# A change to a kernel

A Trainium2 kernel in Tile. Each change is traced through the code before it is run; then its result is given, and at the end why.

## The inputs

From the reference program:

~~~python
D_MODEL = 1024
BATCH = 1
SEQ = 512
DEPTH = 1
POOL_WINDOWS = (2, 4, 8, 16)
N_POOL_GROUPS = len(POOL_WINDOWS)
POOL_WIDTH = D_MODEL // 2
POOL_GROUP = POOL_WIDTH // N_POOL_GROUPS
N_HEADS = 4
HEAD_DIM = D_MODEL // 16
V_HEAD_DIM = 2 * HEAD_DIM
QK_WIDTH = N_HEADS * 2 * HEAD_DIM
ATTN_WIDTH = N_HEADS * V_HEAD_DIM
Q_BLOCK = 128
OFF_POOL = 0
OFF_Q = OFF_POOL + POOL_WIDTH
OFF_K = OFF_Q + QK_WIDTH
OFF_V = OFF_K + QK_WIDTH
OFF_GP = OFF_V + ATTN_WIDTH
OFF_GA = OFF_GP + D_MODEL
IN_WIDTH = OFF_GA + D_MODEL
N_GROUPS = 4
EXPERTS_PER_GROUP = 8
N_EXPERTS = N_GROUPS * EXPERTS_PER_GROUP
TOP_K = 2
D_EXPERT = D_MODEL // 2
ROW_BLOCK = 512
EPS = 1e-6
kernel_name = "hybrid_pool_diffattn_hmoe_block"
_drawn_inputs = setup_inputs
def setup_inputs(seed: int = 0) -> dict:
    key = jax.random.key(seed)
    ks = jax.random.split(key, 24)
    f32 = jnp.float32
    nrm = lambda k, shape, fan: jax.random.normal(k, shape, f32) * (fan ** -0.5)
    gain = lambda k, shape: 1.0 + 0.02 * jax.random.normal(k, shape, f32)
    L = DEPTH
    return {
        "x": jax.random.normal(ks[0], (BATCH, SEQ, D_MODEL), f32),
        "norm1_g": gain(ks[1], (L, D_MODEL)),
        "w_in": nrm(ks[2], (L, D_MODEL, IN_WIDTH), D_MODEL),
        "pool_w": nrm(ks[3], (L, N_POOL_GROUPS, POOL_GROUP, POOL_GROUP), POOL_GROUP),
        "pool_scale": gain(ks[4], (L, POOL_WIDTH)),
        "w_pool_up": nrm(ks[5], (L, POOL_WIDTH, D_MODEL), POOL_WIDTH),
        "q_norm_g": gain(ks[6], (L, HEAD_DIM)),
        "k_norm_g": gain(ks[7], (L, HEAD_DIM)),
        "lambda_q1": 0.1 * jax.random.normal(ks[8], (L, HEAD_DIM), f32),
        "lambda_k1": 0.1 * jax.random.normal(ks[9], (L, HEAD_DIM), f32),
        "lambda_q2": 0.1 * jax.random.normal(ks[10], (L, HEAD_DIM), f32),
        "lambda_k2": 0.1 * jax.random.normal(ks[11], (L, HEAD_DIM), f32),
        "subln_g": gain(ks[12], (L, V_HEAD_DIM)),
        "w_attn_up": nrm(ks[13], (L, ATTN_WIDTH, D_MODEL), ATTN_WIDTH),
        "w_out": nrm(ks[14], (L, D_MODEL, D_MODEL), D_MODEL),
        "norm2_g": gain(ks[15], (L, D_MODEL)),
        "w_router_group": nrm(ks[16], (L, D_MODEL, N_GROUPS), D_MODEL),
        "b_router_group": 0.01 * jax.random.normal(ks[17], (L, N_GROUPS), f32),
        "w_router_expert": nrm(ks[18], (L, D_MODEL, N_EXPERTS), D_MODEL),
        "b_router_expert": 0.01 * jax.random.normal(ks[19], (L, N_EXPERTS), f32),
        "w_expert_gate": nrm(ks[20], (L, N_EXPERTS, D_MODEL, D_EXPERT), D_MODEL),
        "w_expert_up": nrm(ks[21], (L, N_EXPERTS, D_MODEL, D_EXPERT), D_MODEL),
        "w_expert_down": nrm(ks[22], (L, N_EXPERTS, D_EXPERT, D_MODEL), D_EXPERT),
    }
def setup_inputs(seed=0):
    import zlib
    import numpy as np
    out = dict(_drawn_inputs(seed))
    spreads = {}
    factors = {'pool_scale': 11.037,
     'q_norm_g': 3.502,
     'k_norm_g': 5.683,
     'lambda_k1': 8.0,
     'lambda_q2': 8.0,
     'subln_g': 11.306,
     'b_router_group': 20.548,
     'b_router_expert': 16.386,
     'norm2_g': 4.089}
    for name, (base, spread) in spreads.items():
        noise = np.random.default_rng([zlib.crc32(name.encode()), seed]).standard_normal(out[name].shape)
        drawn = base * np.exp(spread * noise) if base else spread * noise
        out[name] = __import__('jax').numpy.asarray(drawn.astype(out[name].dtype))
    for name, factor in factors.items():
        out[name] = (out[name] * factor).astype(out[name].dtype)
    return out
~~~

## The kernel

This version passes the check below. Parts that the changes do not touch are left out, as marked.

~~~python
import math
from contextlib import ExitStack
import concourse.bass as bass
import concourse.tile as tile
from concourse import mybir
from concourse.bass import ds
from concourse._compat import with_exitstack
F32 = mybir.dt.float32
F32R = mybir.dt.float32r
BF16 = mybir.dt.bfloat16
I32 = mybir.dt.int32
AF = mybir.ActivationFunctionType
OP = mybir.AluOpType
AX = mybir.AxisListType
ET = mybir.EngineType
SEQ, D = 512, 1024
NT, ND = SEQ // 128, D // 128
H, HD = 4, 64
POOL_W = (2, 4, 8, 16)
OFF_POOL, OFF_Q, OFF_K, OFF_V, OFF_GP, OFF_GA = 0, 512, 1024, 1536, 2048, 3072
NG, EPG, NE = 4, 8, 32
DE = 512
CAP = 64
NOV = 16
EPS = 1e-6
LAM_INIT = 0.8 - 0.6 * math.exp(-0.3 * 0)
NEG = -1.0e30
NBIG = 21
NSM = 9
LEAD = 6
@with_exitstack
def hybrid_block_kernel(
    ctx: ExitStack,
    tc: tile.TileContext,
    x: bass.AP,
    norm1_g: bass.AP,
    w_in: bass.AP,
    pool_w: bass.AP,
# ... lines 39 to 58 left out
):
# ... lines 60 to 64 left out
    const = ctx.enter_context(tc.tile_pool(name="const", bufs=1))
    tiny = ctx.enter_context(tc.tile_pool(name="tiny", bufs=3))
    big = ctx.enter_context(tc.tile_pool(name="big", bufs=NBIG))
    sm = ctx.enter_context(tc.tile_pool(name="sm", bufs=NSM))
    psum = ctx.enter_context(tc.tile_pool(name="psum", bufs=8, space=bass.MemoryType.PSUM))
    ctx.enter_context(tc.manual_schedule())
    names = iter(range(10 ** 6))
    def S(shape, dt=F32, name="s"):
        return big.tile(shape, dt, tag="S", name=f"{name}{next(names)}")
    def T(name="t"):
        return sm.tile([128, 528], F32, tag="T", name=f"{name}{next(names)}")
    def bank(name="b", shape=(128, 512)):
        return psum.tile(list(shape), F32, tag="B", name=f"{name}{next(names)}")
    def small(shape, tag, dt=F32, bufs=3):
        return tiny.tile(shape, dt, tag=tag, name=f"{tag}{next(names)}", bufs=bufs)
    mm = nc.tensor.matmul
    tt = nc.vector.tensor_tensor
    ts = nc.vector.tensor_scalar
    stt = nc.vector.scalar_tensor_tensor
    def f(ap):
        return ap.bitcast(F32)
    xt = [S([128, 2, D], name="x") for _ in range(2)]
    def x_tile(t):
        return xt[t // 2][:, t % 2, :]
    def load_x(t):
        nc.sync.dma_start(x_tile(t), x_rows[t * 128:(t + 1) * 128, :])
    def bcast(ap, n):
        return bass.AP(tensor=ap.tensor, offset=ap.offset, ap=[[0, 128], [1, n]])
    pieces = []
    for c0 in (OFF_Q, OFF_K, OFF_V, OFF_POOL, OFF_GP, OFF_GP + 512, OFF_GA):
# ... lines 95 to 97 left out
    N_GEMM = len(pieces)
# ... lines 99 to 101 left out
    def stage_to(n):
        while n_loaded[0] < min(n, len(pieces)):
            i = n_loaded[0]
            w, k0, c0 = pieces[i]
            if c0 is None:
                st = S([128, 2, D], name="w")
                nc.sync.dma_start(st, w[k0 * 128:(k0 + 2) * 128, :].rearrange("(k p) c -> p k c", p=128))
            else:
                st = S([128, 4, 512], name="w")
                nc.sync.dma_start(st, w[k0 * 128:(k0 + 4) * 128, c0:c0 + 512].rearrange("(k p) c -> p k c", p=128))
            staged[i] = st
            n_loaded[0] += 1
    def split_to(n):
        while n_split[0] < min(n, 4 * len(pieces)):
            i, c = divmod(n_split[0], 4)
            wide = pieces[i][2] is None
            if c == 0:
                stage_to(i + 1)
                shape = [128, 2, D] if wide else [128, 4, 512]
                ready[i] = (S(shape, F32R, name="wh"), S(shape, F32R, name="wl"))
            hi, lo = ready[i]
            if wide:
                k, hf = divmod(c, 2)
                cs = slice(hf * 512, (hf + 1) * 512)
                src, hi, lo = staged[i][:, k, cs], hi[:, k, cs], lo[:, k, cs]
            else:
                src, hi, lo = staged[i][:, c, :], hi[:, c, :], lo[:, c, :]
            nc.scalar.copy(hi, src)
            tt(lo, src, f(hi), op=OP.subtract)
            if c == 3:
                del staged[i]
                stage_to(i + 3)
            n_split[0] += 1
# ... lines 135 to 141 left out
    jp = const.tile([128, 128], F32, name="jp")
    nc.gpsimd.iota(jp, pattern=[[1, 128]], base=0, channel_multiplier=-1, allow_small_or_imprecise_dtypes=True)
    ident = const.tile([128, 128], F32, name="ident")
    ts(ident, jp, 0.0, None, op0=OP.is_equal)
    mhalf = const.tile([128, 8], F32, name="mhalf")
    nc.gpsimd.memset(mhalf, -0.5)
    def rsqrt(r, ms):
        nc.gpsimd.tensor_tensor(r, ms, mhalf[:, :ms.shape[-1]], op=OP.pow)
    qk_g = const.tile([128, 2], F32, name="qk_g")
    lam_v = const.tile([128, 4, HD], F32, name="lam_v")
    cols = const.tile([128, 8], F32, name="cols")
    wgrp = S([128, 4, 4, 128], name="wgrp")
    wr = const.tile([128, ND, NG + NE], F32, name="wr")
    br = const.tile([128, NG + NE], F32, name="br")
# ... lines 156 to 168 left out
    g2c = const.tile([128, ND], F32, name="g2c")
# ... lines 170 to 173 left out
    rc = const.tile([128, 16], F32, name="rc")
    neglam = const.tile([128, 1], F32, name="neglam")
    dist = T("dist")[:, :SEQ]
    nc.gpsimd.iota(dist, pattern=[[-1, SEQ]], base=SEQ - 128, channel_multiplier=1,
                   allow_small_or_imprecise_dtypes=True)
    nc.gpsimd.affine_select(dist, dist, pattern=[[-1, SEQ]], base=SEQ - 128, channel_multiplier=1,
                            compare_op=OP.is_ge, fill=-NEG)
    nc.gpsimd.iota(rc, pattern=[[1, 16]], base=1, channel_multiplier=0, allow_small_or_imprecise_dtypes=True)
    def late_consts():
        for h in range(H):
            ts(bias4[:, h, :], dist, -(2.0 ** (-8.0 * (h + 1) / H)), None, op0=OP.mult)
        nc.vector.reciprocal(rc, rc)
        tt(wr, wr, g2c[:, :, None].to_broadcast([128, ND, NG + NE]), op=OP.mult)
        ts(qk_g[:, 0:1], qk_g[:, 0:1], HD ** -0.5, None, op0=OP.mult)
        ts(cols[:, 4:5], cols[:, 4:5], 1.0 - LAM_INIT, None, op0=OP.mult)
        lsum = const.tile([128, 2], F32, name="lsum")
        lscr = const.tile([128, HD], F32, name="lscr")
        for i in range(2):
            stt(lscr, lam_v[:, 2 * i, :], 1.0, lam_v[:, 2 * i + 1, :], op0=OP.mult, op1=OP.mult,
                accum_out=lsum[:, i:i + 1])
        nc.scalar.activation(lsum, lsum, AF.Exp)
        stt(neglam, lsum[:, 1:2], -LAM_INIT, lsum[:, 0:1], op0=OP.add, op1=OP.subtract)
    hT = [(S([128, 4, SEQ], F32R, name="hTh"), S([128, 4, SEQ], F32R, name="hTl")) for _ in range(2)]
    rst = const.tile([128, NT], F32, name="rst")
    def h_norm(t):
        xn = S([128, 2, D], name="xn")
        ss = small([128, 1], "ss")
        nc.scalar.activation(xn[:, 1, :], x_tile(t), AF.Square, accum_out=ss)
        ms = small([128, 1], "ms")
        ts(ms, ss, 1.0 / D, EPS, op0=OP.mult, op1=OP.add)
        rsqrt(rst[:, t:t + 1], ms)
        stt(xn[:, 0, :], x_tile(t), rst[:, t:t + 1], g1, op0=OP.mult, op1=OP.mult)
        return xn
    def h_transpose(t, xn):
        for half in range(2):
            p = bank("tx", (128, 4, 128))
            for j in range(4):
                c = half * 4 + j
                nc.tensor.transpose(p[:, j, :], xn[:, 0, c * 128:(c + 1) * 128], ident)
            hi, lo = hT[half]
            s = slice(t * 128, (t + 1) * 128)
            nc.scalar.copy(hi[:, :, s], p)
            tt(lo[:, :, s], p, f(hi[:, :, s]), op=OP.subtract)
    def tok_unit(b, i, kh, t, src, first, last):
        whi, wlo = ready[i]
        ahi, alo = src[kh]
        s = slice(t * 128, (t + 1) * 128)
        for k in range(4):
            mm(b, ahi[:, k, s], whi[:, k, :], start=first and k == 0, stop=False)
            mm(b, ahi[:, k, s], wlo[:, k, :], start=False, stop=False)
            mm(b, alo[:, k, s], whi[:, k, :], start=False, stop=last and k == 3)
    def ch_unit(b, i, blk, src, first, last):
        whi, wlo = ready[i]
        ahi, alo = src
        s = slice(blk * 128, (blk + 1) * 128)
        for k in range(4):
            mm(b, whi[:, k, s], ahi[:, k, :], start=first and k == 0, stop=False)
            mm(b, whi[:, k, s], alo[:, k, :], start=False, stop=False)
            mm(b, wlo[:, k, s], ahi[:, k, :], start=False, stop=last and k == 3)
# ... lines 233 to 248 left out
    def qk_transpose(qs, which, t):
        p = bank("tq", (128, 4, 128))
        for h in range(H):
            nc.tensor.transpose(p[:, h, :], qs[:, h * 128:(h + 1) * 128], ident)
        dst = (qT, kT)[which]
        nc.scalar.mul(dst[:, :, t * 128:(t + 1) * 128], p, qk_g[:, which:which + 1])
    oT = (S([128, H, SEQ], F32R, name="oTh"), S([128, H, SEQ], F32R, name="oTl"))
    def attention():
        st = {}
# ... lines 258 to 280 left out
        def combine(c):
            i, h = divmod(c, H)
            n = (i + 1) * 128
            ssum = st["s", i]
            p0, p1 = st.pop(("p", c))
            r = small([128, 1], "r1")
            nc.vector.reciprocal(r, ssum[:, h, 1:2])
            cf = small([128, 1], "cf")
            stt(cf, r, neglam, ssum[:, h, 0:1], op0=OP.mult, op1=OP.mult)
            stt(p0[:, :n], p1[:, :n], cf, p0[:, :n], op0=OP.mult, op1=OP.add)
            st["a", c] = p0
        def transpose_a(c):
            i, h = divmod(c, H)
            a = st.pop(("a", c))
            b = bank("ta", (128, 4, 128))
            for j in range(i + 1):
                nc.tensor.transpose(b[:, j, :], a[:, j * 128:(j + 1) * 128], ident)
            aT = T("aT")
            nc.scalar.copy(aT[:, :(i + 1) * 128], b[:, :i + 1, :].rearrange("p a b -> p (a b)"))
            st["aT", c] = aT
        def av(c):
            i, h = divmod(c, H)
            if h == 0:
                st["o", i] = bank("o", (128, H, 128))
            aT = st.pop(("aT", c))
            for j in range(i + 1):
                mm(st["o", i][:, h, :], aT[:, j * 128:(j + 1) * 128], vv[:, j, h * 128:(h + 1) * 128],
                   start=j == 0, stop=j == i)
        def sub_norm(i):
            o = st.pop(("o", i))
            ssum = st.pop(("s", i))
            sq = T("osq")
            nc.scalar.activation(sq[:, :512], o.rearrange("p a b -> p (a b)"), AF.Square)
            ms = small([128, H], "oms")
            nc.vector.tensor_reduce(ms, sq[:, :512].rearrange("p (a b) -> p a b", b=128), axis=AX.X, op=OP.add)
            e = small([128, H], "oe")
            stt(e, ssum[:, :, 0], EPS, ssum[:, :, 0], op0=OP.mult, op1=OP.mult)
            stt(ms, ms, 1.0 / 128, e, op0=OP.mult, op1=OP.add)
            r = small([128, H], "or")
            rsqrt(r, ms)
            on = T("on")
            tt(on[:, :512].rearrange("p (a b) -> p a b", b=128), o, r[:, :, None].to_broadcast([128, H, 128]),
               op=OP.mult)
            st["on", i] = on
        def o_transpose(i):
            on = st.pop(("on", i))
            b = bank("to", (128, H, 128))
            for h in range(H):
                nc.tensor.transpose(b[:, h, :], on[:, h * 128:(h + 1) * 128], ident)
            s = slice(i * 128, (i + 1) * 128)
            nc.scalar.mul(oT[0][:, :, s], b, cols[:, 4:5])
            stt(oT[1][:, :, s], b, cols[:, 4:5], f(oT[0][:, :, s]), op0=OP.mult, op1=OP.subtract)
        n = NT * H
        for s in range(n + 5):
            if s - 3 >= 0 and s - 3 < n:
                av(s - 3)
            if s >= 4 and (s - 4) % H == H - 1 and s - 4 < n:
                sub_norm((s - 4) // H)
            if s >= 5 and (s - 5) % H == H - 1 and s - 5 < n:
                o_transpose((s - 5) // H)
            if 0 <= s - 2 < n:
# ... lines 342 to 344 left out
            if 0 <= s - 1 < n:
                combine(s - 1)
            yield
    yT = (S([128, 4, SEQ], F32R, name="yTh"), S([128, 4, SEQ], F32R, name="yTl"))
    def pool_group(g, b):
        w = POOL_W[g]
        PAD = 16
        u = T("u")
        nc.gpsimd.memset(u[:, :PAD], 0.0)
        nc.scalar.copy(u[:, PAD:], b)
        s = u
        k = 1
        while k < w:
            n = T("us")
            nc.gpsimd.memset(n[:, :PAD], 0.0)
            nc.gpsimd.tensor_tensor(n[:, PAD:], s[:, PAD:], s[:, PAD - k:PAD + SEQ - k], op=OP.add)
            s = n
            k *= 2
        d = T("ud")
        stt(d[:, w:SEQ], s[:, PAD + w:], 1.0 / w, u[:, PAD + w:], op0=OP.mult, op1=OP.subtract)
        tt(d[:, :w], s[:, PAD:PAD + w], rc[:, :w], op=OP.mult)
        tt(d[:, :w], d[:, :w], u[:, PAD:PAD + w], op=OP.subtract)
        yield
        p = bank("y")
        mm(p, wgrp[:, 0, g, :], d[:, :SEQ], start=True, stop=True)
        nc.scalar.mul(yT[0][:, g, :], p, cols[:, g:g + 1])
        stt(yT[1][:, g, :], p, cols[:, g:g + 1], f(yT[0][:, g, :]), op0=OP.mult, op1=OP.subtract)
        yield
    tasks = []
    unit_no = [0]
    def tick():
        unit_no[0] += 1
        u = unit_no[0]
        extra = max(0, u - 4 * (N_GEMM - 2)) if u < 4 * N_GEMM else 8
        split_to(u + LEAD + extra)
        due = [x for x in tasks if x[0] <= u]
        for x in due:
            tasks.remove(x)
        for x in due:
            x[1]()
    def after(n, fn):
        tasks.append((unit_no[0] + n, fn))
    xns = [h_norm(0)]
    bq = [bank("q") for _ in range(NT)]
    h_transpose(0, xns[0])
    split_to(2)
    xns.append(h_norm(1))
    split_to(4)
    for t in range(NT):
        if t + 1 < NT:
            h_transpose(t + 1, xns[t + 1])
        if t + 2 < NT:
            xns.append(h_norm(t + 2))
        tok_unit(bq[t], 0, 0, t, hT, True, False)
        unit_no[0] += 1
        if t >= 1:
            split_to(4 + 2 * t - 1)
    late_consts()
    split_to(8)
    def qk_done(b, which, t):
        qs = qk_norm(b)
        after(4, lambda: qk_transpose(qs, which, t))
    for t in range(NT):
        tok_unit(bq[t], 1, 1, t, hT, False, True)
        qk_done(bq[t], 0, t)
        tick()
    bk = [bank("k") for _ in range(NT)]
    for kh in range(2):
        for t in range(NT):
# ... lines 414 to 418 left out
    def att_step():
        for _ in att:
            after(2, att_step)
            break
    after(5, att_step)
    bv = [bank("v") for _ in range(NT)]
    for kh in range(2):
        for t in range(NT):
# ... lines 427 to 430 left out
    def ch_group(i0, src2, evac):
        bs = [bank("g") for _ in range(4)]
        for kh in range(len(src2)):
            i = i0 + kh
            for blk in range(4):
                ch_unit(bs[blk], i, blk, src2[kh], kh == 0, kh == len(src2) - 1)
                if kh == len(src2) - 1:
                    evac(blk, bs[blk])
                tick()
    def evac_u(g, b):
        gen = pool_group(g, b)
        next(gen)
        after(7, lambda: next(gen))
    ch_group(6, hT, evac_u)
    gate_raw = {}
    def evac_gate(n):
        gate_raw[n] = S([128, 4, SEQ], name="gate")
        def go(blk, b):
            nc.scalar.copy(gate_raw[n][:, blk, :], b)
        return go
    ch_group(8, hT, evac_gate(0))
    ch_group(10, hT, evac_gate(1))
    ch_group(12, hT, evac_gate(2))
    def sigmoid(n):
        for blk in range(4):
            nc.scalar.activation(gate_raw[n][:, blk, :], gate_raw[n][:, blk, :], AF.Sigmoid)
    merged = [(S([128, 4, SEQ], F32R, name="mh"), S([128, 4, SEQ], F32R, name="ml")) for _ in range(2)]
    def evac_pool(n):
        def go(blk, b):
            tt(gate_raw[n][:, blk, :], b, gate_raw[n][:, blk, :], op=OP.mult)
        return go
    def evac_attn(n):
        def go(blk, b):
            m = T("m")[:, :SEQ]
            tt(m, b, gate_raw[2 + n][:, blk, :], op=OP.mult)
            tt(m, m, gate_raw[n][:, blk, :], op=OP.add)
            hi, lo = merged[n]
            nc.scalar.copy(hi[:, blk, :], m)
            tt(lo[:, blk, :], m, f(hi[:, blk, :]), op=OP.subtract)
        return go
    sigmoid(0)
    ch_group(14, [yT], evac_pool(0))
    sigmoid(1)
    ch_group(15, [yT], evac_pool(1))
    for _ in att:
# ... lines 476 to 479 left out
    def evac_ga1(blk, b):
        nc.scalar.activation(gate_raw[3][:, blk, :], b, AF.Sigmoid)
    ch_group(17, hT, evac_ga1)
    stage_to(len(pieces))
    acc = [S([128, 2, D], name="acc") for _ in range(2)]
    def acc_t(t):
        return acc[t // 2][:, t % 2, :]
    for t in range(2):
        nc.sync.dma_start(acc[t], x_rows[t * 256:(t + 1) * 256, :].rearrange("(t p) d -> p t d", p=128))
    g2 = S([128, 2, D], name="g2")[:, 0, :]
    nc.sync.dma_start(g2, bcast(norm2_g, D))
    ch_group(19, [oT], evac_attn(1))
    ew = {}
    order = []
    for e in range(0, NE, 2):
        for w in "gud":
            for half in range(2):
                for par in range(2):
                    order.append((w, e + par, half))
    e_next = [0]
    def expert_ap(w, e, half):
        e = ds(e, 1) if isinstance(e, int) else e
        if w == "d":
            return w_down[e].rearrange("e (p j) n -> p (e j) n", j=4)[:, 2 * half:2 * half + 2, :]
        src = w_gate if w == "g" else w_up
        return src[e].rearrange("e (p j) n -> p (e j) n", j=8)[:, 4 * half:4 * half + 4, :]
    def prefetch(n):
        for _ in range(n):
            if e_next[0] < len(order):
                key = order[e_next[0]]
                e_next[0] += 1
                st = S([128, 2, 1024] if key[0] == "d" else [128, 4, 512], name="e")
                nc.sync.dma_start(st, expert_ap(*key))
                ew[key] = st
    hn = [(S([128, 2, ND, 128], F32R, name="hnh"), S([128, 2, ND, 128], F32R, name="hnl")) for _ in range(2)]
    iota_e = const.tile([128, NE], F32, name="iota_e")
    nc.gpsimd.iota(iota_e, pattern=[[-1, NE]], base=NE, channel_multiplier=0, allow_small_or_imprecise_dtypes=True)
    slot1 = const.tile([128, CAP], F32, name="slot1")
    nc.gpsimd.iota(slot1, pattern=[[1, CAP]], base=1, channel_multiplier=0, allow_small_or_imprecise_dtypes=True)
    ones_b = const.tile([128, 128], BF16, name="ones_b")
    nc.gpsimd.memset(ones_b, 1.0)
    tri = const.tile([128, 128], BF16, name="tri")
    ts(tri, jp, 0.0, None, op0=OP.is_gt)
    A_b = const.tile([128, NT, NE], BF16, name="A_b")
    R1 = const.tile([128, NT, NE], F32, name="R1")
    Wst = const.tile([128, NT, NE, 2], F32R, name="Wst")
    xg = {}
    sel = {}
    def x2_half(t, hf, b):
        a = acc_t(t)[:, hf * 512:(hf + 1) * 512]
        tt(a, b, a, op=OP.add)
        if hf == 0:
            sel[t] = {"ss": small([128, 2], "ss2")}
        nc.scalar.activation(T("sq2")[:, :512], a, AF.Square, accum_out=sel[t]["ss"][:, hf:hf + 1])
    def x2_rstd(t):
        ss = sel[t]["ss"]
        ms = small([128, 1], "ms")
        tt(ms, ss[:, 0:1], ss[:, 1:2], op=OP.add)
        ts(ms, ms, 1.0 / D, EPS, op0=OP.mult, op1=OP.add)
        sel[t]["r"] = small([128, 1], "r2", bufs=4)
        rsqrt(sel[t]["r"], ms)
    def hn_split(t):
        if t % 2 == 0:
            xg[t // 2] = S([128, 2, ND, 128], name="xg")
        hi, lo = hn[t // 2]
        v = xg[t // 2][:, t % 2]
        nc.scalar.mul(v, acc_t(t).rearrange("p (q j) -> p j q", j=ND), sel[t]["r"])
        nc.gpsimd.tensor_tensor(v, v, g2.rearrange("p (q j) -> p j q", j=ND), op=OP.mult)
        nc.scalar.copy(hi[:, t % 2], v)
        nc.gpsimd.tensor_tensor(lo[:, t % 2], v, f(hi[:, t % 2]), op=OP.subtract)
    def rt_transpose(t, hf):
        sel[t]["T", hf] = T("xgT")[:, :512].rearrange("p (j q) -> p j q", j=4)
        p = bank("th", (128, 4, 128))
        for j in range(4):
            c = hf * 4 + j
            nc.tensor.transpose(p[:, j, :], acc_t(t)[:, c * 128:(c + 1) * 128], ident)
        nc.scalar.copy(sel[t]["T", hf], p)
    def rt_logits(t, hf):
        if hf == 0:
            sel[t]["lgp"] = bank("lg")
        for j in range(hf * 4, hf * 4 + 4):
            mm(sel[t]["lgp"][:, :NG + NE], sel[t]["T", hf][:, j % 4, :], wr[:, j, :], start=j == 0, stop=j == ND - 1)
    def rt_select(t):
        q = sel[t]
        lg = small([128, NG + NE], "lg")
        stt(lg, q.pop("lgp")[:, :NG + NE], q["r"], br, op0=OP.mult, op1=OP.add)
        mg = small([128, 1], "mg")
        nc.vector.tensor_reduce(mg, lg[:, :NG], axis=AX.X, op=OP.max)
        cand = small([128, NE], "cand")
        best = small([128, 1], "best")
        stt(cand[:, :NG], lg[:, :NG], mg, iota_e[:, :NG], op0=OP.is_equal, op1=OP.mult)
        nc.vector.tensor_reduce(best, cand[:, :NG], axis=AX.X, op=OP.max)
        pen = small([128, NG], "pen")
        ts(pen, iota_e[:, :NG], best, NEG, op0=OP.not_equal, op1=OP.mult)
        le = small([128, NG, EPG], "le")
        tt(le, lg[:, NG:].rearrange("p (g e) -> p g e", e=EPG), pen[:, :, None].to_broadcast([128, NG, EPG]),
           op=OP.add)
        le = le.rearrange("p g e -> p (g e)")
        m1 = small([128, 1], "m1")
        nc.vector.tensor_reduce(m1, le, axis=AX.X, op=OP.max)
        c1 = small([128, NE], "c1")
        b1 = small([128, 1], "b1")
        stt(c1, le, m1, iota_e, op0=OP.is_equal, op1=OP.mult)
        nc.vector.tensor_reduce(b1, c1, axis=AX.X, op=OP.max)
        o1 = small([128, NE], "o1")
        ts(o1, iota_e, b1, None, op0=OP.is_equal)
        le2 = small([128, NE], "le2")
        stt(le2, o1, 2.0 * NEG, le, op0=OP.mult, op1=OP.add)
        m2 = small([128, 1], "m2")
        nc.vector.tensor_reduce(m2, le2, axis=AX.X, op=OP.max)
        c2 = small([128, NE], "c2")
        b2 = small([128, 1], "b2")
        stt(c2, le2, m2, iota_e, op0=OP.is_equal, op1=OP.mult)
        nc.vector.tensor_reduce(b2, c2, axis=AX.X, op=OP.max)
        o2 = small([128, NE], "o2")
        ts(o2, iota_e, b2, None, op0=OP.is_equal)
        tt(A_b[:, t, :], o1, o2, op=OP.add)
        q["v"] = (lg, le, mg, m1, m2, o1, o2)
    def rt_rank(t):
        rk = bank("rk")
        for s in range(t):
            mm(rk[:, :NE], ones_b, A_b[:, s, :], start=s == 0, stop=False)
        mm(rk[:, :NE], tri, A_b[:, t, :], start=t == 0, stop=True)
        stt(R1[:, t, :], rk[:, :NE], 1.0, A_b[:, t, :], op0=OP.add, op1=OP.mult)
    def rt_weights(t):
        lg, le, mg, m1, m2, o1, o2 = sel[t]["v"]
        nm = small([128, 2], "nm")
        ts(nm[:, 0:1], mg, -1.0, None, op0=OP.mult)
        ts(nm[:, 1:2], m1, -1.0, None, op0=OP.mult)
        ex = small([128, NG + NE], "ex")
        sums = small([128, 2], "sums")
        pv = small([128, 2], "pv")
        nc.scalar.activation(ex[:, :NG], lg[:, :NG], AF.Exp, bias=nm[:, 0:1], accum_out=sums[:, 0:1])
        nc.scalar.activation(ex[:, NG:], le, AF.Exp, bias=nm[:, 1:2], accum_out=sums[:, 1:2])
        nc.scalar.activation(pv[:, 0:1], m1, AF.Exp, bias=nm[:, 1:2])
        nc.scalar.activation(pv[:, 1:2], m2, AF.Exp, bias=nm[:, 1:2])
        rs = small([128, 2], "rs")
        nc.vector.reciprocal(rs, sums)
        pp = small([128, 2], "pp")
        ps = small([128, 1], "ps")
        ts(pp, pv, rs[:, 1:2], None, op0=OP.mult)
        tt(ps, pp[:, 0:1], pp[:, 1:2], op=OP.add)
        rp = small([128, 1], "rp")
        nc.vector.reciprocal(rp, ps)
        ts(pp, pp, rs[:, 0:1], rp, op0=OP.mult, op1=OP.mult)
        wt = small([128, NE], "wt")
        ts(wt, o1, pp[:, 0:1], None, op0=OP.mult)
        stt(wt, o2, pp[:, 1:2], wt, op0=OP.mult, op1=OP.add)
        nc.vector.tensor_copy(Wst[:, t, :, 0], wt)
        tt(Wst[:, t, :, 1], wt, f(Wst[:, t, :, 0]), op=OP.subtract)
    def out_unit(b, t, hf, kq):
        s = slice(t * 128, (t + 1) * 128)
        ahi, alo = merged[kq]
        for k in range(4):
            whi, wlo = ready[N_GEMM + 2 * kq + k // 2]
            cs = slice(hf * 512, (hf + 1) * 512)
            wh, wl = whi[:, k % 2, cs], wlo[:, k % 2, cs]
            first, last = kq == 0 and k == 0, kq == 1 and k == 3
            mm(b, ahi[:, k, s], wh, start=first, stop=False)
            mm(b, ahi[:, k, s], wl, start=False, stop=False)
            mm(b, alo[:, k, s], wh, start=False, stop=last)
    for t in range(NT):
        for hf in range(2):
            b = bank("wo")
            for kq in range(2):
                out_unit(b, t, hf, kq)
                if kq == 1:
                    x2_half(t, hf, b)
                    if hf == 1:
                        x2_rstd(t)
                    if t < NT - 1 or hf == 0:
                        after(2, lambda t=t, hf=hf: rt_transpose(t, hf))
                        after(3, lambda t=t, hf=hf: rt_logits(t, hf))
                        if hf == 1:
                            after(1, lambda t=t: hn_split(t))
                            after(3, lambda t=t: rt_select(t))
                            after(6, lambda t=t: rt_rank(t))
                            after(6, lambda t=t: rt_weights(t))
                tick()
    t = NT - 1
    rt_transpose(t, 1)
    rt_logits(t, 1)
    rt_select(t)
    for x in tasks:
        x[1]()
    hn_split(t)
    rt_rank(t)
    rt_weights(t)
    def make_P(P, t, col, sl):
        ne, n_slot = P.shape[2:]
        tt(P[:, t], sl[:, None, :].to_broadcast([128, ne, n_slot]),
           col[:, t, :, None].to_broadcast([128, ne, n_slot]), op=OP.is_equal)
    def gather(P, t0, t1, st):
        Pf = P.rearrange("p t e s -> p t (e s)")
        n = Pf.shape[2]
        per = 512 // n
        if t0 == 0:
            st["b"] = [bank("xg", (128, per, n)) for _ in range(ND // per)]
            st["x"] = S([128, ND, n], name="xT")
        for i, b in enumerate(st["b"]):
            for t in range(t0, t1):
                hi, lo = hn[t // 2]
                for j in range(per):
                    mm(b[:, j, :], hi[:, t % 2, i * per + j, :], Pf[:, t, :], start=t == 0 and j == 0, stop=False)
                    mm(b[:, j, :], lo[:, t % 2, i * per + j, :], Pf[:, t, :], start=False,
                       stop=t == NT - 1 and j == per - 1)
            if t1 == NT:
                (nc.scalar.copy if i % 2 else nc.vector.tensor_copy)(st["x"][:, i * per:(i + 1) * per, :], b)
        return st["x"]
    def scatter_mats(Pp, np_, e0, w):
        b = bank("tp", (128, 4, 128))
        for t in range(NT):
            nc.tensor.transpose(b[:np_, t, :], f(Pp(t)), ident)
        PT = T("PT")[:, :SEQ].bitcast(F32R)
        nc.vector.tensor_copy(PT[:np_], b[:np_].rearrange("p a b -> p (a b)"))
        bw = bank("ws")
        ne = w.shape[2]
        for t in range(NT):
            mm(bw[:np_, :2 * ne], Pp(t), w[:, t].rearrange("p e k -> p (e k)"), start=t == 0, stop=t == NT - 1)
        ws = small([128, 4], "ws")
        nc.vector.tensor_copy(ws[:np_, :2 * ne], bw[:np_, :2 * ne])
        wv = small([128, 1], "wv")
        for par in range(ne):
            s = slice(par * CAP, (par + 1) * CAP)
            tt(wv[s], ws[s, 2 * par:2 * par + 1], ws[s, 2 * par + 1:2 * par + 2], op=OP.add)
        return PT, wv
    def ffn_in(b, w, xs, halves):
        n = len(xs)
        for half in range(2):
            for k in range(4):
                j = half * 4 + k
                for par in range(n):
                    s = slice(par * CAP, (par + 1) * CAP)
                    mm(b[s, :], xs[par][:, j, :], halves[half][par][:, k, :], start=j == 0, stop=j == 7)
    def ffn_h(bg_, bu, np_):
        sg = T("sg")[:, :512]
        nc.scalar.activation(sg[:np_], bg_[:np_], AF.Silu)
        h = T("h")[:, :512].rearrange("p (j q) -> p j q", j=4)
        tt(h[:np_], bu[:np_].rearrange("p (q j) -> p j q", j=4), sg[:np_].rearrange("p (q j) -> p j q", j=4),
           op=OP.mult)
        return h
    def ffn_hT(h, np_):
        b = bank("ht", (128, 4, 128))
        for j in range(4):
            nc.tensor.transpose(b[:, j, :np_], h[:np_, j, :], ident[:np_, :np_])
        hTt = T("hT")[:, :512].rearrange("p (j q) -> p j q", j=4)
        nc.vector.tensor_copy(hTt[:, :, :np_], b[:, :, :np_])
        return hTt
    def ffn_down(hTt, halves, n):
        ys = [bank("y"), bank("y")]
        for j in range(4):
            for dh in range(2):
                for par in range(n):
                    s = slice(par * CAP, (par + 1) * CAP)
                    mm(ys[dh][s, :], hTt[:, j, s], halves[j // 2][par][:, j % 2, dh * 512:(dh + 1) * 512],
                       start=j == 0, stop=j == 3)
        return ys
    def y_split(ys, wv, np_):
        yhl = S([128, 2, D], F32R, name="yhl")
        for dh in range(2):
            s = slice(dh * 512, (dh + 1) * 512)
            nc.scalar.mul(yhl[:np_, 0, s], ys[dh][:np_], wv[:np_])
            stt(yhl[:np_, 1, s], ys[dh][:np_], wv[:np_], f(yhl[:np_, 0, s]), op0=OP.mult, op1=OP.subtract)
        return yhl
    def scatter(PT, yhl, np_, done=None):
        for t in range(NT):
            for dh in range(2):
                s = slice(dh * 512, (dh + 1) * 512)
                b = bank("sc")
                for k in range(2):
                    mm(b, PT[:np_, t * 128:(t + 1) * 128], yhl[:np_, k, s], start=k == 0, stop=k == 1)
                a = acc_t(t)[:, s]
                tt(a, b, a, op=OP.add)
            if done:
                done(t)
    def take(w, e):
        return [[ew.pop((w, e + par, half)) for par in range(2)] for half in range(2)]
    groups = {}
    def prep_group(g, stages=((0, NT),), st=None):
        st = {} if st is None else st
        for t0, t1 in stages:
            if t0 == 0:
                st["P"] = S([128, NT, 4, CAP], F32R, name="P")
            for t in range(t0, t1):
                make_P(st["P"], t, R1[:, :, 4 * g:4 * g + 4], slot1)
            gather(st["P"], t0, t1, st)
        groups[g] = (st["P"], st["x"])
    prefetch(12)
    prep_group(0)
    prev = None
    def store(t):
        nc.sync.dma_start(out_rows[t * 128:(t + 1) * 128, :], acc_t(t))
    cnt = bank("cnt")
    for t in range(NT):
        mm(cnt[:, :NE], ones_b, A_b[:, t, :], start=t == 0, stop=t == NT - 1)
    nb = const.tile([128, NE], F32, name="nb")
    ts(nb, cnt[:, :NE], float(CAP), None, op0=OP.is_gt)
    for b in range(2, SEQ // CAP):
        stt(nb, cnt[:, :NE], float(b * CAP), nb, op0=OP.is_gt, op1=OP.add)
    end = const.tile([128, 2, NE], F32, name="end")
    nc.vector.tensor_copy(end[:, 0, :], nb)
    k, cur = 1, 0
    while k < NE:
        nc.vector.tensor_copy(end[:, 1 - cur, :k], end[:, cur, :k])
        tt(end[:, 1 - cur, k:], end[:, cur, k:], end[:, cur, :NE - k], op=OP.add)
        cur, k = 1 - cur, 2 * k
    iota_o = const.tile([128, NOV], F32, name="iota_o")
    nc.gpsimd.iota(iota_o, pattern=[[1, NOV]], base=0, channel_multiplier=0, allow_small_or_imprecise_dtypes=True)
    before = const.tile([128, NOV, NE], F32, name="before")
    tt(before, end[:, cur, None, :].to_broadcast([128, NOV, NE]), iota_o[:, :, None].to_broadcast([128, NOV, NE]),
       op=OP.is_le)
    ov = const.tile([128, NOV + 1], F32, name="ov")
    nc.vector.tensor_reduce(ov[:, :NOV], before, axis=AX.X, op=OP.add)
    ts(ov[:, :NOV], ov[:, :NOV], float(NE - 1), None, op0=OP.min)
    nc.vector.tensor_copy(ov[:, NOV:], end[:, cur, NE - 1:])
    ov_i = const.tile([128, NOV + 1], I32, name="ov_i")
    nc.vector.tensor_copy(ov_i, ov)
    tt(before, before, nb[:, None, :].to_broadcast([128, NOV, NE]), op=OP.mult)
    offs = const.tile([128, NOV], F32, name="offs")
    nc.vector.tensor_reduce(offs, before, axis=AX.X, op=OP.add)
    tt(offs, iota_o, offs, op=OP.subtract)
    ts(offs, offs, 1.0, float(CAP), op0=OP.add, op1=OP.mult)
    for p in range(NE // 2):
        e = 2 * p
        g = p // 2
        P, xT = groups[g]
        c0 = (p % 2) * 2 * CAP
        xs = [xT[:, :, c0 + par * CAP:c0 + (par + 1) * CAP] for par in range(2)]
        bg_ = bank("gate")
        ffn_in(bg_, "g", xs, take("g", e))
        prefetch(4)
        if prev:
            scatter(*prev)
        bu = bank("up")
        ffn_in(bu, "u", xs, take("u", e))
        prefetch(4)
        h = ffn_h(bg_, bu, 128)
        Pf = P.rearrange("p t e s -> p t (e s)")
        PT, wv = scatter_mats(lambda t: Pf[:, t, c0:c0 + 2 * CAP], 128, e, Wst[:, :, e:e + 2, :])
        if p % 2 == 1 and g + 1 < NE // 4:
            prep_group(g + 1)
        hTt = ffn_hT(h, 128)
        ys = ffn_down(hTt, take("d", e), 2)
        prefetch(4)
        yhl = y_split(ys, wv, 128)
        prev = (PT, yhl, 128)
    scatter(*prev)
    n_over = nc.values_load(ov_i[0:1, NOV:NOV + 1], min_val=0, max_val=NOV - 1)
    with tc.For_i(0, n_over, 1) as i:
        e = nc.values_load(ov_i[0:1, ds(i, 1)], min_val=0, max_val=NE - 1)
        rcol = small([128, NT], "rcol", bufs=1)
        ts(rcol, R1[:, :, ds(e, 1)].rearrange("p t o -> p (t o)"), offs[:, ds(i, 1)], None, op0=OP.subtract)
        wcol = small([128, NT, 1, 2], "wcol", F32R, bufs=1)
        nc.vector.tensor_copy(wcol, f(Wst[:, :, ds(e, 1), :]))
        tl = {}
        for w in "gud":
# ... lines 836 to 840 left out
        P = S([128, NT, 1, CAP], F32R, name="P")
# ... lines 842 to 853 left out
_INS = ['x', 'norm1_g', 'w_in', 'pool_w', 'pool_scale', 'w_pool_up', 'q_norm_g', 'k_norm_g', 'lambda_q1', 'lambda_k1',
        'lambda_q2', 'lambda_k2', 'subln_g', 'w_attn_up', 'w_out', 'norm2_g', 'w_router_group', 'b_router_group',
        'w_router_expert', 'b_router_expert', 'w_expert_gate', 'w_expert_up', 'w_expert_down']
_OUTS = [((1, 512, 1024), 'float32')]
def kernel(**inputs):
# ... lines 859 to 863 left out
    for name in _INS:
        a = _np.ascontiguousarray(inputs[name])
        arrays[f"in_{name}_dram"] = a
        args.append(nc.dram_tensor(f"in_{name}_dram", a.shape, mybir.dt.from_np(a.dtype), kind="ExternalInput").ap())
    for i, (shape, dtype) in enumerate(_OUTS):
        args.append(nc.dram_tensor(f"out_{i}_dram", shape, mybir.dt.float32, kind="ExternalOutput").ap())
# ... lines 870 to 874 left out
~~~

## The check

Each version is built for the chip and then run in the instruction-level simulator with its race detector on. The run must end, and the outputs must be finite and agree with the reference within bounds. A version can fail by a data race, a semaphore race, a deadlock, NaN or inf, wrong values, a read of memory that it has not written, or a refusal by the build. The simulator fills memory that was never written with NaN and refuses most reads of bytes that still belong to an earlier tile. Tile gives a tile its slot at its first write; tiles of one tag take their slots in the order in which the code first writes them, while other ready work may be reordered; a deadlock over slots is found when the kernel is built. The race detector takes semaphore waits and drains, with what follows from them, as order. Queue order serves between TensorE's matmuls and transposes, except in the row-tile case below; on another engine it does not order a compute instruction's write after an earlier compute instruction's read, whatever the distance. It also counts as data races, when nothing orders them, two engines on one PSUM bank and 32-partition quadrant, reads included; two matmuls from different row tiles of one tiling mode into one bank and quadrant; and two Pool instructions in which different Q7 cores both read or both write the same 16 partitions, the cores being counted from each operand's start partition. A wait on an engine's compute instruction covers its earlier compute instructions. Most reads of SBUF or PSUM bytes last written under another tensor's name are refused, padding included.

## Change 1, to the kernel above

~~~diff
--- before.py
+++ after.py
@@ -9,6 +9,7 @@
 F32R = mybir.dt.float32r
 BF16 = mybir.dt.bfloat16
 I32 = mybir.dt.int32
+U32 = mybir.dt.uint32
 AF = mybir.ActivationFunctionType
 OP = mybir.AluOpType
 AX = mybir.AxisListType
@@ -25,8 +26,8 @@
 EPS = 1e-6
 LAM_INIT = 0.8 - 0.6 * math.exp(-0.3 * 0)
 NEG = -1.0e30
-NBIG = 21
-NSM = 9
+NBIG = 20
+NSM = 14
 LEAD = 6
 @with_exitstack
 def hybrid_block_kernel(
@@ -360,6 +361,7 @@
             nc.gpsimd.tensor_tensor(n[:, PAD:], s[:, PAD:], s[:, PAD - k:PAD + SEQ - k], op=OP.add)
             s = n
             k *= 2
+        yield
         d = T("ud")
         stt(d[:, w:SEQ], s[:, PAD + w:], 1.0 / w, u[:, PAD + w:], op0=OP.mult, op1=OP.subtract)
         tt(d[:, :w], s[:, PAD:PAD + w], rc[:, :w], op=OP.mult)
@@ -384,19 +386,17 @@
             x[1]()
     def after(n, fn):
         tasks.append((unit_no[0] + n, fn))
-    xns = [h_norm(0)]
     bq = [bank("q") for _ in range(NT)]
-    h_transpose(0, xns[0])
-    split_to(2)
-    xns.append(h_norm(1))
+    xn = h_norm(0)
+    h_transpose(0, xn)
     split_to(4)
     for t in range(NT):
         if t + 1 < NT:
-            h_transpose(t + 1, xns[t + 1])
-        if t + 2 < NT:
-            xns.append(h_norm(t + 2))
+            xn = h_norm(t + 1)
         tok_unit(bq[t], 0, 0, t, hT, True, False)
         unit_no[0] += 1
+        if t + 1 < NT:
+            h_transpose(t + 1, xn)
         if t >= 1:
             split_to(4 + 2 * t - 1)
     late_consts()
@@ -440,6 +440,7 @@
     def evac_u(g, b):
         gen = pool_group(g, b)
         next(gen)
+        after(4, lambda: next(gen))
         after(7, lambda: next(gen))
     ch_group(6, hT, evac_u)
     gate_raw = {}
@@ -512,8 +513,10 @@
                 nc.sync.dma_start(st, expert_ap(*key))
                 ew[key] = st
     hn = [(S([128, 2, ND, 128], F32R, name="hnh"), S([128, 2, ND, 128], F32R, name="hnl")) for _ in range(2)]
-    iota_e = const.tile([128, NE], F32, name="iota_e")
-    nc.gpsimd.iota(iota_e, pattern=[[-1, NE]], base=NE, channel_multiplier=0, allow_small_or_imprecise_dtypes=True)
+    iota_g = const.tile([128, NG], F32, name="iota_g")
+    nc.gpsimd.iota(iota_g, pattern=[[-1, NG]], base=NG, channel_multiplier=0, allow_small_or_imprecise_dtypes=True)
+    iota_u = const.tile([128, NE], F32, name="iota_u")
+    nc.gpsimd.iota(iota_u, pattern=[[1, NE]], base=0, channel_multiplier=0, allow_small_or_imprecise_dtypes=True)
     slot1 = const.tile([128, CAP], F32, name="slot1")
     nc.gpsimd.iota(slot1, pattern=[[1, CAP]], base=1, channel_multiplier=0, allow_small_or_imprecise_dtypes=True)
     ones_b = const.tile([128, 128], BF16, name="ones_b")
@@ -538,13 +541,19 @@
         ts(ms, ms, 1.0 / D, EPS, op0=OP.mult, op1=OP.add)
         sel[t]["r"] = small([128, 1], "r2", bufs=4)
         rsqrt(sel[t]["r"], ms)
-    def hn_split(t):
+    def hn_scale(t):
         if t % 2 == 0:
             xg[t // 2] = S([128, 2, ND, 128], name="xg")
+        v = xg[t // 2][:, t % 2]
+        a, g = (z.rearrange("p (q j) -> p j q", j=ND) for z in (acc_t(t), g2))
+        if t == NT - 1:
+            stt(v, a, sel[t]["r"], g, op0=OP.mult, op1=OP.mult)
+        else:
+            nc.scalar.mul(v, a, sel[t]["r"])
+            nc.gpsimd.tensor_tensor(v, v, g, op=OP.mult)
+    def hn_split(t):
         hi, lo = hn[t // 2]
         v = xg[t // 2][:, t % 2]
-        nc.scalar.mul(v, acc_t(t).rearrange("p (q j) -> p j q", j=ND), sel[t]["r"])
-        nc.gpsimd.tensor_tensor(v, v, g2.rearrange("p (q j) -> p j q", j=ND), op=OP.mult)
         nc.scalar.copy(hi[:, t % 2], v)
         nc.gpsimd.tensor_tensor(lo[:, t % 2], v, f(hi[:, t % 2]), op=OP.subtract)
     def rt_transpose(t, hf):
@@ -562,57 +571,46 @@
     def rt_select(t):
         q = sel[t]
         lg = small([128, NG + NE], "lg")
-        stt(lg, q.pop("lgp")[:, :NG + NE], q["r"], br, op0=OP.mult, op1=OP.add)
+        stt(lg, q["lgp"][:, :NG + NE], q["r"], br, op0=OP.mult, op1=OP.add)
         mg = small([128, 1], "mg")
         nc.vector.tensor_reduce(mg, lg[:, :NG], axis=AX.X, op=OP.max)
-        cand = small([128, NE], "cand")
+        cand = small([128, NG], "cand")
         best = small([128, 1], "best")
-        stt(cand[:, :NG], lg[:, :NG], mg, iota_e[:, :NG], op0=OP.is_equal, op1=OP.mult)
-        nc.vector.tensor_reduce(best, cand[:, :NG], axis=AX.X, op=OP.max)
+        stt(cand, lg[:, :NG], mg, iota_g, op0=OP.is_equal, op1=OP.mult)
+        nc.vector.tensor_reduce(best, cand, axis=AX.X, op=OP.max)
         pen = small([128, NG], "pen")
-        ts(pen, iota_e[:, :NG], best, NEG, op0=OP.not_equal, op1=OP.mult)
+        ts(pen, iota_g, best, NEG, op0=OP.not_equal, op1=OP.mult)
         le = small([128, NG, EPG], "le")
         tt(le, lg[:, NG:].rearrange("p (g e) -> p g e", e=EPG), pen[:, :, None].to_broadcast([128, NG, EPG]),
            op=OP.add)
         le = le.rearrange("p g e -> p (g e)")
-        m1 = small([128, 1], "m1")
-        nc.vector.tensor_reduce(m1, le, axis=AX.X, op=OP.max)
-        c1 = small([128, NE], "c1")
-        b1 = small([128, 1], "b1")
-        stt(c1, le, m1, iota_e, op0=OP.is_equal, op1=OP.mult)
-        nc.vector.tensor_reduce(b1, c1, axis=AX.X, op=OP.max)
+        top = small([128, 8], "top")
+        nc.vector.max(top, le)
+        idx = small([128, 8], "idx", U32)
+        nc.vector.max_index(idx, top, le)
+        idf = small([128, 2], "idf")
+        nc.vector.tensor_copy(idf, idx[:, 0:2])
         o1 = small([128, NE], "o1")
-        ts(o1, iota_e, b1, None, op0=OP.is_equal)
-        le2 = small([128, NE], "le2")
-        stt(le2, o1, 2.0 * NEG, le, op0=OP.mult, op1=OP.add)
-        m2 = small([128, 1], "m2")
-        nc.vector.tensor_reduce(m2, le2, axis=AX.X, op=OP.max)
-        c2 = small([128, NE], "c2")
-        b2 = small([128, 1], "b2")
-        stt(c2, le2, m2, iota_e, op0=OP.is_equal, op1=OP.mult)
-        nc.vector.tensor_reduce(b2, c2, axis=AX.X, op=OP.max)
-        o2 = small([128, NE], "o2")
-        ts(o2, iota_e, b2, None, op0=OP.is_equal)
-        tt(A_b[:, t, :], o1, o2, op=OP.add)
-        q["v"] = (lg, le, mg, m1, m2, o1, o2)
+        ts(o1, iota_u, idf[:, 0:1], None, op0=OP.is_equal)
+        stt(A_b[:, t, :], iota_u, idf[:, 1:2], o1, op0=OP.is_equal, op1=OP.add)
+        q["v"] = (lg, le, mg, top, idf, o1)
     def rt_rank(t):
-        rk = bank("rk")
+        rk = sel[t].pop("lgp")[:, 64:64 + NE]
         for s in range(t):
-            mm(rk[:, :NE], ones_b, A_b[:, s, :], start=s == 0, stop=False)
-        mm(rk[:, :NE], tri, A_b[:, t, :], start=t == 0, stop=True)
-        stt(R1[:, t, :], rk[:, :NE], 1.0, A_b[:, t, :], op0=OP.add, op1=OP.mult)
+            mm(rk, ones_b, A_b[:, s, :], start=s == 0, stop=False)
+        mm(rk, tri, A_b[:, t, :], start=t == 0, stop=True)
+        stt(R1[:, t, :], rk, 1.0, A_b[:, t, :], op0=OP.add, op1=OP.mult)
     def rt_weights(t):
-        lg, le, mg, m1, m2, o1, o2 = sel[t]["v"]
+        lg, le, mg, top, idf, o1 = sel[t]["v"]
         nm = small([128, 2], "nm")
         ts(nm[:, 0:1], mg, -1.0, None, op0=OP.mult)
-        ts(nm[:, 1:2], m1, -1.0, None, op0=OP.mult)
+        ts(nm[:, 1:2], top[:, 0:1], -1.0, None, op0=OP.mult)
         ex = small([128, NG + NE], "ex")
         sums = small([128, 2], "sums")
         pv = small([128, 2], "pv")
         nc.scalar.activation(ex[:, :NG], lg[:, :NG], AF.Exp, bias=nm[:, 0:1], accum_out=sums[:, 0:1])
         nc.scalar.activation(ex[:, NG:], le, AF.Exp, bias=nm[:, 1:2], accum_out=sums[:, 1:2])
-        nc.scalar.activation(pv[:, 0:1], m1, AF.Exp, bias=nm[:, 1:2])
-        nc.scalar.activation(pv[:, 1:2], m2, AF.Exp, bias=nm[:, 1:2])
+        nc.scalar.activation(pv, top[:, 0:2], AF.Exp, bias=nm[:, 1:2])
         rs = small([128, 2], "rs")
         nc.vector.reciprocal(rs, sums)
         pp = small([128, 2], "pp")
@@ -624,7 +622,9 @@
         ts(pp, pp, rs[:, 0:1], rp, op0=OP.mult, op1=OP.mult)
         wt = small([128, NE], "wt")
         ts(wt, o1, pp[:, 0:1], None, op0=OP.mult)
-        stt(wt, o2, pp[:, 1:2], wt, op0=OP.mult, op1=OP.add)
+        o2 = small([128, NE], "o2")
+        ts(o2, iota_u, idf[:, 1:2], pp[:, 1:2], op0=OP.is_equal, op1=OP.mult)
+        tt(wt, wt, o2, op=OP.add)
         nc.vector.tensor_copy(Wst[:, t, :, 0], wt)
         tt(Wst[:, t, :, 1], wt, f(Wst[:, t, :, 0]), op=OP.subtract)
     def out_unit(b, t, hf, kq):
@@ -638,33 +638,45 @@
             mm(b, ahi[:, k, s], wh, start=first, stop=False)
             mm(b, ahi[:, k, s], wl, start=False, stop=False)
             mm(b, alo[:, k, s], wh, start=False, stop=last)
-    for t in range(NT):
-        for hf in range(2):
-            b = bank("wo")
-            for kq in range(2):
-                out_unit(b, t, hf, kq)
+    def out_done(t, hf, b):
+        x2_half(t, hf, b)
+        if hf == 1:
+            x2_rstd(t)
+        if t == NT - 1 and hf == 1:
+            return
+        after(2, lambda: rt_transpose(t, hf))
+        after(3, lambda: rt_logits(t, hf))
+        if hf == 1:
+            after(1, lambda: hn_scale(t))
+            after(3, lambda: rt_select(t))
+            after(3, lambda: hn_split(t))
+            after(6, lambda: rt_rank(t))
+            after(6, lambda: rt_weights(t))
+            after(7, lambda: prep_P(0, t, t + 1, first))
+    first = {}
+    def out_proj():
+        for t in range(NT):
+            bs = [bank("wo") for _ in range(2)]
+            for hf, kq in ((0, 0), (1, 0), (0, 1), (1, 1)) if t == 0 else ((0, 0), (0, 1), (1, 0), (1, 1)):
+                out_unit(bs[hf], t, hf, kq)
                 if kq == 1:
-                    x2_half(t, hf, b)
-                    if hf == 1:
-                        x2_rstd(t)
-                    if t < NT - 1 or hf == 0:
-                        after(2, lambda t=t, hf=hf: rt_transpose(t, hf))
-                        after(3, lambda t=t, hf=hf: rt_logits(t, hf))
-                        if hf == 1:
-                            after(1, lambda t=t: hn_split(t))
-                            after(3, lambda t=t: rt_select(t))
-                            after(6, lambda t=t: rt_rank(t))
-                            after(6, lambda t=t: rt_weights(t))
+                    out_done(t, hf, bs[hf])
                 tick()
-    t = NT - 1
-    rt_transpose(t, 1)
-    rt_logits(t, 1)
-    rt_select(t)
-    for x in tasks:
-        x[1]()
-    hn_split(t)
-    rt_rank(t)
-    rt_weights(t)
+        t = NT - 1
+        rt_transpose(t, 1)
+        rt_logits(t, 1)
+        hn_scale(t)
+        for x in sorted(tasks, key=lambda x: x[0]):
+            x[1]()
+        hn_split(t)
+        rt_select(t)
+        gather(first["P"], 0, t, first)
+        rt_rank(t)
+        prep_P(0, t, t + 1, first)
+        prefetch(12)
+        gather(first["P"], t, t + 1, first)
+        groups[0] = (first["P"], first["x"])
+        rt_weights(t)
     def make_P(P, t, col, sl):
         ne, n_slot = P.shape[2:]
         tt(P[:, t], sl[:, None, :].to_broadcast([128, ne, n_slot]),
@@ -755,17 +767,17 @@
     def take(w, e):
         return [[ew.pop((w, e + par, half)) for par in range(2)] for half in range(2)]
     groups = {}
-    def prep_group(g, stages=((0, NT),), st=None):
-        st = {} if st is None else st
-        for t0, t1 in stages:
-            if t0 == 0:
-                st["P"] = S([128, NT, 4, CAP], F32R, name="P")
-            for t in range(t0, t1):
-                make_P(st["P"], t, R1[:, :, 4 * g:4 * g + 4], slot1)
-            gather(st["P"], t0, t1, st)
+    def prep_P(g, t0, t1, st):
+        if t0 == 0:
+            st["P"] = S([128, NT, 4, CAP], F32R, name="P")
+        for t in range(t0, t1):
+            make_P(st["P"], t, R1[:, :, 4 * g:4 * g + 4], slot1)
+    def prep_group(g):
+        st = {}
+        prep_P(g, 0, NT, st)
+        gather(st["P"], 0, NT, st)
         groups[g] = (st["P"], st["x"])
-    prefetch(12)
-    prep_group(0)
+    out_proj()
     prev = None
     def store(t):
         nc.sync.dma_start(out_rows[t * 128:(t + 1) * 128, :], acc_t(t))
~~~

### Trace

1. Hunks in order.
 - `U32` is added; `NBIG` goes 21→20 (tag "S") and `NSM` 9→14 (tag "T").
 - `pool_group` gains a `yield`, and `evac_u` gains `after(4, ...)`.
 - The prologue puts `h_norm(t+1)` before unit t and `h_transpose(t+1)` after it.
 - `iota_e` becomes `iota_g` and `iota_u`.
 - `hn_split` is divided into `hn_scale` and `hn_split`, with a Vector form for t=3.
 - `rt_select` uses `max`/`max_index`; `rt_rank` writes columns 64:96 of the logits bank; `rt_weights` reads `top` and `idf`.
 - `out_done`/`out_proj` build group 0's P early, gather in two stages and prefetch between them.

2. Space. S slot: 4·512·4 = 8192 B. T slot: 528·4 = 2112 B. Before: 21·8192+9·2112 = 191040. After: 20·8192+14·2112 = 193408. Printed const tiles come to about 9376 B. Printed tiny tags come to about 4930 B, where the old selection tags took about 6466 B. The printed total rises from about 206850 to 207714, against about 212,800 (about 208 KiB). About 5.0 KiB is left for left-out tiles, where about 5.8 KiB was left before. Net growth is under 1 KiB. The left-out tiles prevent an exact close; a 4 KiB `g1` would still fit.

3. Prologue. `tok_unit(..., t, ...)` reads `hT[0]` columns t·128. `h_transpose(0)` precedes the loop, and `h_transpose(t+1)` ends trip t, so t=0 and t=3 both find their columns written. `ready[0]` is complete through `split_to(4)`. Banks: four "q" and two "tx", six of eight.

4. Generator. `pool_group` now has three yields and gets three `next` calls (at once, +4, +7), so there is no StopIteration. `gen` is local to each call.

5. T slots. Evacuations come at units 28..31, and d of group 0 at tick 32. At group 3's adds: three earlier groups hold u and s (6), and group 3 holds u and two sums (3), giving 9. Attention at s=5 holds about p0, p1, one a and one aT, giving 13. At tick 33 the count is about 14. Part of scores is left out, so this is approximate, but nothing printed passes 14 in a closed circle.

6. S slots with 20: is there a circular wait? First, does the passing code stay within 21 in code order? `qT`, `kT`, `vv` and `bias4` are 8 KiB each by their indexing and cannot fit in the const remainder, so they are S. At tick 47: hT 4, those 4, oT 2, yT 2, gates 2, ready 11/12/13 6, staged 2 = 22. The passing code therefore already waits for a slot freed by later code; code-order excess alone is no deadlock.
 With 20, `wh` of piece 13 waits, and the Activation queue behind it. The slot comes from unit 47, the last of piece 11. TensorE work before it in that tick uses data made in earlier steps, and three of the four "g" banks are already evacuated, so TensorE reaches unit 47.

7. ch_group(19). At unit 76: oT 2, gates 2, merged[0] 2, ready 19/20/21 6, staged 3, acc 2, g2 1 = 18; merged[1] makes 20. At tick 78 piece 22's pair makes 21 and `wl` waits. Units 78 and 79 need only piece 19, oT and banks they hold, and then release four slots. This closes.

8. out_proj. A task made before tick k is due at k−1+n. `hn_split(2)` falls at tick 14: merged 4, w_out 8, acc 2, g2 1, hn[0] 2, xg[1] 1, P 1 (tick 10) = 19, and hn[1] makes 21. The Pool write of `lo` waits. Unit 15, `(1, 0)` of t=3, is the last user of merged[0] and w_out pieces 0 and 1. It reads nothing from Pool's pending work and its bank is free, so it runs and releases six.

9. Expert loop. acc 2, hn 4, P, xT and 12 staged = 20; `yhl` is the 21st. Activation waits in `y_split`. The next `ffn_in(bg_, ...)` on TensorE needs only loaded weights, xT and one bank besides the two `ys`; it precedes `scatter(*prev)` in code and frees four slots. The next `prefetch(4)` comes after `yhl` in tag order, so it cannot take that slot. This costs time, with no cycle.

10. First gather. At `prefetch(12)`: acc 2, hn 4, P 1, 12 = 19, and xT makes 20. Banks: four "xg" plus lg of t=3, five.

11. PSUM in `rt_rank`. Its start clears the bank's written bits, but the logits group has stopped and its data stay. For t≥1 the first matmul needs only A_b[0]; could it meet the Vector read of columns 0:36? Both go through the same tile, and bank-level dependencies order the pair. Each later `R1` read follows the stop. The slot is held from logits to rank, so two lg, two wo and one th make five. The split gather keeps `start` only at t==0, j==0 of each bank; no other tensor enters those banks in between, so sums carry on.

12. Selection values. Masked logits become −1e30 exactly or nearly so, while the chosen group has 8 experts, so `top` holds its eight. `idx` U32 is cast by `tensor_copy(idf, idx[:, 0:2])` and compared with `iota_u` 0..31. `pv` is exp(top−top0) for both columns. `o2` is made in `rt_weights` before use. `iota_g` is 4..1, so a tie picks the first group, as before. Pointer scalars are all fp32. An exact tie between the top two logits is unlikely for fp32 draws. `stt` into bf16 A_b writes only 0 and 1.

13. Task order. `sorted` is stable: rank(2) and weights(2) are due at 17, prep_P(2) at 18. P[:,0..2] are written before `gather(..., 0, 3, ...)`, and P[:,3] before the second stage. `hn_scale` precedes `hn_split` for every t: +1 against +3, and in sequence for t=3. `make_P`, `gather`, `groups` and `prefetch` exist when `out_proj()` is called. Small tags of three outlast select to weights, since a token block spans four units. `lgp` is popped only in rank.

14. Weighing. No certain fault appears. The riskiest point is the cut to 20 S slots, with a slot deadlock the likeliest failure. It is closed at each peak by TensorE work, unit 15 and the next `ffn_in`, that needs nothing from the stalled queue. The riskiest new access is rank's write into the logits bank, closed by `sel[t].pop("lgp")[:, 64:64 + NE]` being the same tile. The forecast is a pass.

Verdict before the run: it passes the check (chance of passing: 77 in 100).

### Result

The version deadlocked.

~~~text
DeadlockException: Deadlock detected!
Tile wl279_1399 (needed by I-1401, InstTensorTensor from kernel.py::131) is waiting for a slot of tag 'S' of pool 'big' (bufs=20); all of that tag's slots are held by bias8_117, gate196_1049, hTh10_126, hTh12_128, hTl11_127, hTl13_129, kT15_132, oTh17_134, oTl18_135, qT14_131, v16_133, w248_1262, w277_1384, wh214_1128, wh250_1281, wh278_1398, wl215_1129, wl251_1282, yTh19_136, yTl20_137.
Tile g266_1329 (needed by I-1441, InstMatmult from kernel.py::231) is waiting for a slot of tag 'B' of pool 'psum' (bufs=8); all of that tag's slots are held by g263_1326, g264_1327, g265_1328, o218_1140, o280_1402, qk288_1423, qk289_1425, ta286_1417.
If the tiles on a line above must be live at the same time, raise bufs= for their tag or give some of them another tag.
  line 882, in kernel: with tile.TileContext(nc) as tc:
~~~

## Trying a fix

Step 6 looks for the first S wait at tick 47, but it comes at tick 43. There the 20 holders are `hT` 4, `qT`, `kT`, `v`, `bias`, `oT` 2, `yT` 2, gate196, the pairs of pieces 10 and 11 (wh214/wl215, wh250/wl251), wh278 of piece 12, and staged w248 and w277. wl279 is the 21st, and `tt(lo, ...)`, I-1401, stops Vector. Unit 43 would free piece 10's pair, but its bank g266 waits on g263 to g265, which piece 11 must finish, and on o218, o280, qk288, qk289 and ta286, whose attention work needs Vector. `NBIG = 20` took the slot that `wl` had. A repair has to remove one live S tile through the whole GEMM phase. Restoring 21 beside `NSM = 14` adds 8192 B to 207714 and overruns about 212,800, and fewer T slots would starve the delayed `d`. Staging one piece ahead instead of two removes that tile.

~~~diff
--- before.py
+++ after.py
@@ -132,5 +132,5 @@
             if c == 3:
                 del staged[i]
-                stage_to(i + 3)
+                stage_to(i + 2)
             n_split[0] += 1
     load_x(0)
~~~

Without w277, tick 43 needs exactly 20 slots. At tick 47 the need is 21 against 20, where the passing kernel had 22 against 21, so each later GEMM wait keeps its old excess. Each piece is still staged before its split. Space is unchanged. The risk lies after `stage_to(len(pieces))`, where nothing is saved: tick 78, `hn_split(2)` and `yhl` each want a 21st slot. Each looks closed by TensorE work with a free bank. A pass is likely. Chance of passing: 80 in 100.

The patched version passed the check.

The run confirms that one staged piece fewer cures the circle, and that the three later peaks close with 20 slots; the patched version was not run on a chip. "would starve the delayed `d`" is unproven, and that qk288 and qk289 need Vector is a guess at left-out lines. The patch gives up the second staged piece, a load overlap. `LEAD = 5`, untried, would open piece 12 after unit 43, so "has to remove one live S tile through the whole GEMM phase" was stricter than the message asks: only the circle at tick 43 had to be broken. Nor is tick 43 the first wait: by the same count tick 39 also wants 21 slots, for `wl251`. That wait closes, because unit 39 frees piece 9's pair and writes a bank that its group opened at kh=0.

## Why change 1 failed

Deciding rule, from message and code: a slot may be awaited only if its release needs nothing queued behind the waiting write. `tc.manual_schedule()`, entered without `engines=`, keeps VectorE's instructions in the order written, so the final `tt` of `sub_norm` stands behind the waiting `tt(lo, src, f(hi), op=OP.subtract)`. Before the change the count of 21 at this tick just filled `NBIG = 21`, so Vector never waited there.

On a chip. The build stops while the instructions are being ordered, so no program exists and nothing reaches a chip.

The trace in hindsight. Step 6 went wrong. It asked the right question but tested only tick 47, and closed with "three of the four "g" banks are already evacuated". At tick 47 the group is at kh=1 and all four banks have been opened at kh=0, so unit 47 needs no new bank. Tick 43, one piece earlier, was never counted; there the releasing unit must open its group's last bank. The printed `bs = [bank("g") for _ in range(4)]`, the kh/blk loops and `split_to(u + LEAD + extra)` give this, and `sub_norm` sharing a step with `av` of h=0 shows a bank freed only by Vector.

Step 14's "closed at each peak" was therefore false: it rested on the peaks chosen in steps 6 to 9. Those of steps 7 to 9 do close with 20 slots, as the patched version shows, but step 7's reason was incomplete. `ch_group(19, [oT], evac_attn(1))` has one source, so units 78 and 79 first write the third and fourth banks of their group, and "banks they hold" is false.

To carry over. When a change lowers `bufs` of a tag, count live slots at every tick that opens a new tile, not only at the highest peak. For each that exceeds the new number, check whether the unit that frees a slot needs anything, directly or through others, from an engine queue that the wait has stalled. A PSUM bank that it must first open counts, as here.
